# A change to a kernel

A Trainium2 kernel in raw Bass for eight cores. Each change is traced through the code before it is run; then its result is given, and at the end why.

## The inputs

From the reference program:

~~~python
D_MODEL = 1024
BATCH = 16
SEQ = 2048
DEPTH = 1
DEC_BATCH = 128
DEC_SEQ = 8
PAST_LEN = 16384
PAGE_SIZE = 128
N_HEADS = 8
QK_NOPE = 64
QK_ROPE = 32
QK_HEAD = QK_NOPE + QK_ROPE
V_HEAD = 64
Q_LORA = 384
KV_LORA = 256
ROPE_THETA = 10000.0
ATTN_SCALE = QK_HEAD ** -0.5
Q_BLOCK = 128
CONV_DIM = 512
CONV_WIDTH = 3
D_FF = int(math.ceil(8 * D_MODEL / 3 / 256)) * 256
ALPHA = (2.0 * DEPTH) ** 0.25
BETA = (8.0 * DEPTH) ** -0.25
LN_EPS = 1e-5
RMS_EPS = 1e-6
SPLITS = [Q_LORA, Q_LORA + KV_LORA, Q_LORA + KV_LORA + QK_ROPE, Q_LORA + KV_LORA + QK_ROPE + 3 * CONV_DIM]
N_IN = SPLITS[-1] + 2 * D_MODEL
def setup_inputs(seed: int = 0) -> dict:
    key = jax.random.key(seed)
    ks = jax.random.split(key, 32)
    n_pages = PAST_LEN // PAGE_SIZE
    n_pool = -(-5 * DEC_BATCH * n_pages // 4)
    L = DEPTH
    def nrm(k, shape, scale):
        return jax.random.normal(k, shape, jnp.float32) * scale
    page_table = jax.random.permutation(ks[5], n_pool)[:DEC_BATCH * n_pages].reshape(DEC_BATCH, n_pages).astype(jnp.int32)
    return {
        'x_prompt': nrm(ks[0], (BATCH, SEQ, D_MODEL), 1.0),
        'x_sample': nrm(ks[1], (DEC_BATCH, DEC_SEQ, D_MODEL), 1.0),
        'cache_kv_latent': nrm(ks[2], (L, n_pool, PAGE_SIZE, KV_LORA), 1.0),
        'cache_k_rope': nrm(ks[3], (L, n_pool, PAGE_SIZE, QK_ROPE), 1.0),
        'state_conv': nrm(ks[4], (L, DEC_BATCH, CONV_WIDTH - 1, CONV_DIM), 1.0),
        'page_table': page_table,
        'c_prompt': nrm(ks[6], (BATCH, D_MODEL), 1.0),
        'c_sample': nrm(ks[7], (DEC_BATCH, D_MODEL), 1.0),
        'w_ada': nrm(ks[8], (L, D_MODEL, 6 * D_MODEL), 0.5 * D_MODEL ** -0.5),
        'b_ada': nrm(ks[9], (L, 6 * D_MODEL), 0.01),
        'w_in': nrm(ks[10], (L, D_MODEL, N_IN), D_MODEL ** -0.5),
        'q_norm_g': 1.0 + nrm(ks[11], (L, Q_LORA), 0.01),
        'kv_norm_g': 1.0 + nrm(ks[12], (L, KV_LORA), 0.01),
        'w_uq': nrm(ks[13], (L, Q_LORA, N_HEADS * QK_HEAD), Q_LORA ** -0.5),
        'w_ukv': nrm(ks[14], (L, KV_LORA, N_HEADS, QK_NOPE + V_HEAD), KV_LORA ** -0.5),
        'w_oa': nrm(ks[15], (L, N_HEADS * V_HEAD, D_MODEL), BETA * (N_HEADS * V_HEAD) ** -0.5),
        'conv_w': nrm(ks[16], (L, CONV_WIDTH, CONV_DIM), CONV_WIDTH ** -0.5),
        'w_oc': nrm(ks[17], (L, CONV_DIM, D_MODEL), BETA * CONV_DIM ** -0.5),
        'w_o': nrm(ks[18], (L, D_MODEL, D_MODEL), BETA * D_MODEL ** -0.5),
        'ln1_g': 1.0 + nrm(ks[19], (L, D_MODEL), 0.01),
        'ln1_b': nrm(ks[20], (L, D_MODEL), 0.01),
        'w_ff1': nrm(ks[21], (L, D_MODEL, D_FF), D_MODEL ** -0.5),
        'w_ff3': nrm(ks[22], (L, D_MODEL, D_FF), D_MODEL ** -0.5),
        'w_ff2': nrm(ks[23], (L, D_FF, D_MODEL), BETA * D_FF ** -0.5),
        'ln2_g': 1.0 + nrm(ks[24], (L, D_MODEL), 0.01),
        'ln2_b': nrm(ks[25], (L, D_MODEL), 0.01),
    }
~~~

## The kernel

This version passes the check below. Parts that the changes do not touch are left out, as marked.

~~~python
import numpy as np
import ml_dtypes
from contextlib import ExitStack
import concourse.bass as bass
import concourse.mybir as mybir
from concourse.bass_utils import run_bass_kernel_spmd
F32 = mybir.dt.float32
BF16 = mybir.dt.bfloat16
I32 = mybir.dt.int32
AF = mybir.ActivationFunctionType
ALU = mybir.AluOpType
AX = mybir.AxisListType
D = 1024
NH = 8
# ... lines 15 to 19 left out
NIN = 4256
# ... lines 21 to 25 left out
PB, SB, T = 2, 16, 8
# ... lines 27 to 34 left out
NV = PB + SB
TS = 4
SW = 128 * TS
NFC = DFF // 128
NFG = NFC // 2
# ... lines 40 to 42 left out
NH2 = 3
NWR = 3
WNAMES = (("w_ada", D, 6 * D), ("w_in", D, NIN), ("w_uq", QL, NH * QKH), ("w_ukv", KVL, NH * 128), ("w_oa", NH * VH, D),
          ("w_oc", CD, D), ("w_o", D, D), ("w_ff1", D, DFF), ("w_ff3", D, DFF), ("w_ff2", DFF, D))
def build(SEQ, NPG, NPOOL):
    NST = SEQ // SW
    NS = PB * NST
# ... lines 50 to 65 left out
    wd = {n: din(n, [a, b]) for n, a, b in WNAMES}
    bada_d = din("b_ada", [1, 6 * D]); badaf_d = din("b_adaf", [128, 16])
# ... lines 68 to 77 left out
    cbT_d = dtmp("cbT_d", [NS + 1, 128, 4, SW], BF16)
    w13_d = dtmp("w13_d", [NFG, 128, 2, 8, 256], BF16); adap_d = dtmp("adap_d", [PB, 4 * D], F32); adas_d = dtmp("adas_d", [SB, T, 4 * D], F32)
    base = (nc.sbuf_base + 191) // 64 * 64
    mark = {"at": base}
    def sb(name, shape, dt=F32):
        off = mark["at"]
        n = 1
        for s in shape[1:]:
            n *= s
        mark["at"] = off + (n * (2 if dt == BF16 else 4) + 31) // 32 * 32
        assert mark["at"] <= nc.sbuf_usable_end, (name, mark["at"])
        return nc.alloc_sbuf_tensor_at("sb_" + name, list(shape), dt, offset=off)
    def sem(name):
        return es.enter_context(nc.semaphore(name))
# ... lines 92 to 127 left out
    w1_begin = mark["at"]
# ... lines 129 to 131 left out
    w_kv2 = sb("w_kv2", [128, 2, NH * 128], BF16)
    mark["at"] = kv_begin
    cb2 = sb("cb2", [128, 4, SW], BF16)
    assert mark["at"] <= w1_begin
    mark["at"] = c_end
    wada = sb("wada", [128, 8, 2 * D], BF16); cTf = sb("cTf", [128, 8, NV])
    assert mark["at"] <= c_end + NXB * TOK * LAT * 2 + 8192 + 1024 + 4096
    mark["at"] = w1_begin
    w_in1 = sb("w_in1", [128, 8, GATE0], BF16); w_uq = sb("w_uq", [128, 3, NH * QKH], BF16)
    hT = [sb(f"hT{i}", [128, 8, SW], BF16) for i in range(2)]; xr = [sb(f"xr{i}", [128, SW]) for i in range(NXR)]
    Z = sb("Z", [128, TS, CONV0])
    nb_begin = mark["at"]
    nb = sb("nb", [128, TS, KR0], BF16); nT = sb("nT", [128, 5, SW], BF16)
    krt = sb("krt", [128, TS, QKR]); krb = sb("krb", [128, TS, QKR], BF16)
    rt1 = [sb(f"rt1_{i}", [128, NH, QKR]) for i in range(2)]; rt2 = [sb(f"rt2_{i}", [128, NH, QKR]) for i in range(2)]
    qb = [sb(f"qb{i}", [128, NH, QKH], BF16) for i in range(2)]; qTp = sb("qTp", [QKH, NH, SW], BF16)
    ks_begin = mark["at"]
    Kst = sb("Kst", [QKN, NH, SW], BF16); krS = sb("krS", [QKR, 1, SW], BF16)
    vs_begin = mark["at"]
    Vst = sb("Vst", [128, NH, TS, VH + 1], BF16)
    u_begin = mark["at"]
    U = sb("U", [128, 4, 2 + SW])
    cg_begin = mark["at"]
    cg = [sb(f"cg{i}", [128, SW]) for i in range(2)]; cvt = [sb(f"cvt{i}", [128, SW]) for i in range(2)]; cbT = sb("cbT", [128, 4, SW], BF16)
    p_end = mark["at"]
    mark["at"] = vs_begin
    Us = sb("Us", [128, 4, SB, 2 + T])
    mark["at"] = nb_begin
    wukT = sb("wukT", [64, NH, KVL], BF16)
    mark["at"] = cg_begin
# ... lines 162 to 168 stand in the diff
    w_g = sb("w_g", [128, 8, 2 * D], BF16); w_oa = sb("w_oa", [128, 4, D], BF16); w_oc = sb("w_oc", [128, 4, D], BF16)
    tg_begin = mark["at"]
    TG = sb("TG", [128, 2, SW])
    mark["at"] = att_end
    wq = [sb(f"wq{i}", [128, 8, D], BF16) for i in range(2)]; badat = sb("badat", [NV, 4 * D])
    assert mark["at"] <= tg_begin
# ... lines 175 to 181 stand in the diff
    assert mark["at"] <= kv_begin - 1024
    mark["at"] = kv_begin
# ... lines 184 to 195 stand in the diff
    more_aT(att_end)
    mark["at"] = att_end
    w_f2 = sb("w_f2", [128, NFC, D], BF16); g2bc = sb("g2bc", [128, D])
    more_aT(nc.sbuf_usable_end)
    mark["at"] = b_begin
# ... lines 201 to 213 stand in the diff
    bank_out = [sem(f"bank_out{i}") for i in range(8)]
    ps_full = sem("ps_full")
    ring_at, small_at, small = [0], [0], [6, 7]
    n_full = [0]
# ... lines 218 to 229 left out
    def full(*k):
        return ps_full, filled_at[k]
    def freed(*k):
        return bank_out[bank_of[k]], freed_at[k]
    const_ld, c_ld, w1_ld, wada_ld, bada_ld = (sem(n) for n in ("const_ld", "c_ld", "w1_ld", "wada_ld", "bada_ld")); wq_ld = [sem("wq_ld0"), sem("wq_ld1")]
    ada_st = sem("ada_st"); c_silu = sem("c_silu"); adaf_rdy = sem("adaf_rdy")
    x_ld = [sem(f"x_ld{i}") for i in range(NXR)]
    hs_rdy, h_rdy, hT_st = sem("hs_rdy"), sem("h_rdy"), sem("hT_st")
    sq_rdy, sd_rdy, rinv_rdy, nb_rdy, ckv_rdy, lat_st = (sem(n) for n in ("sq_rdy", "sd_rdy", "rinv_rdy", "nb_rdy", "ckv_rdy", "lat_st"))
    krt_rdy, krb_rdy, kr_st = sem("krt_rdy"), sem("krb_rdy"), sem("kr_st")
    qnope_rdy, qr_rdy = sem("qnope_rdy"), sem("qr_rdy")
    cg_rdy, cb_st, cvo_st, us_ld, us_rdy, cvo_rdy = (sem(n) for n in ("cg_rdy", "cb_st", "cvo_st", "us_ld", "us_rdy", "cvo_rdy"))
    k_st, v_st, q_st, q_ld = sem("k_st"), sem("v_st"), sem("q_st"), [sem("q_ld0"), sem("q_ld1")]; k_ld = [sem(f"k_ld{i}") for i in range(NH)]; v_ld = [sem(f"v_ld{i}") for i in range(NH)]
    kv_ones, qrz_zero, qrz_act, qrz_dve, eps_rdy = sem("kv_ones"), sem("qrz_zero"), sem("qrz_act"), sem("qrz_dve"), sem("eps_rdy")
    nm_rdy, pv_done, o_rdy, oT_st = sem("nm_rdy"), sem("pv_done"), sem("o_rdy"), sem("oT_st")
# ... lines 245 to 251 stand in the diff
    g2_ld, ln2_ld, g1_ld = sem("g2_ld"), sem("ln2_ld"), sem("g1_ld")
    silu_rdy, mv2_rdy, lsd2_rdy, nmr2_rdy, xh2_rdy, y_rdy = (sem(n) for n in ("silu_rdy", "mv2_rdy", "lsd2_rdy", "nmr2_rdy", "xh2_rdy", "y_rdy"))
    y_st = [sem(f"y_st{i}") for i in range(NR)]; xr_ld = [sem(f"xr_ld{i}") for i in range(NR)]
    dve_step, act_step = sem("dve_step"), sem("act_step")
# ... lines 256 to 272 left out
    def chunks_of(si):
        return [(t, d) for t in range(TS) for d in range(si + 1)]
# ... lines 275 to 278 left out
    order = [b * NST + q for b in range(PB) for q in range(NST, 0, -1)]
    place = {p: i for i, p in enumerate(order)}
    heads = [(p, hh) for p in order for hh in range(NH)]
    blks = [(j, i) for j, (p, hh) in enumerate(heads) for i in range(len(blocks_of((p - 1) % NST)))]
    def last_block(j):
        return len(blocks_of((heads[j][0] - 1) % NST)) - 1
    blk_no = {ji: k for k, ji in enumerate(blks)}
    def pv_val(p, hh):
        j = place[p] * NH + hh
        return blk_no[j, last_block(j)] + 1
    def chunks_at(j, i):
        if j + 2 >= len(heads):
            return []
        cs, n = chunks_of((heads[j + 2][0] - 1) % NST), last_block(j) + 1
        return [(t, d) for c, (t, d) in enumerate(cs) if c * n // len(cs) == i]
# ... lines 294 to 297 left out
    def page_unit(i):
        return (i // (NU + 1)) * NU + i % (NU + 1) - 1
    def unit_of_page(n):
        return (n // NU) * (NU + 1) + n % NU + 1
# ... lines 302 to 308 stand in the diff
            y += 1
            while k < h0 + (h1 - h0) * y // n_yield:
                third(k)
                k += 1
        assert y == n_yield and k == h1, (y, n_yield)
    def group_a(a):
        return a // NST if a < NS else PB
    NROW = NS * TS + 1
    MERGES = [p - 1 for p in order] + [NS]
# ... lines 318 to 323 stand in the diff
        i = place[heads[blks[k][0]][0]]
        if i == 0:
            return []
        a, k0, k1 = MERGES[i - 1], step0[i] + (20 if i == 1 else 4), step0[i + 1]
# ... lines 328 to 332 left out
    def row_at(a, c):
        t = (c - 10) // 3
        return (a + 1) * TS + t if c >= 10 and c % 3 == 1 and t < TS and (a + 1) * TS + t < NROW else None
    def turned_after(a, t):
        return [n for n in ((a + 1) * TS + i for i in ((0, 1), (2,), (3,), ())[t]) if n < NROW]
    def w_use(a, g):
# ... lines 339 to 346 stand in the diff
    def pe_program(h):
        def open1(*k):
            if k[0] in SMALL:
# ... lines 350 to 375 left out
        def mm(o, lhs, rhs, KC):
            for kc in range(KC):
                m = h.matmul(o, lhs(kc), rhs(kc), start=kc == 0, stop=kc == KC - 1)
            return m
        def proj(p):
# ... lines 381 to 411 left out
            if p:
                yield
                h.wait_ge(*freed("nT", p, nt - 1))
# ... lines 415 to 434 left out
            else:
                h.wait_ge(*freed("nT", 0, 0))
# ... lines 437 to 457 left out
        def rowmax(j, t, d):
            p, hh = heads[j]
            if t == 0 and d == 0:
                if hh == 0:
                    h.wait_ge(q_ld[place[p] % 2], 16 * (place[p] // 2 + 1))
                if place[p] % NST == 0:
                    h.wait_ge(k_ld[hh], 16 * (place[p] // NST + 1))
# ... lines 465 to 472 left out
        def maxrow(j):
            h.wait_ge(nm_rdy, j + 1)
            open1("mr", j)
            o = bank_bf("mr", j)
            for t in range(TS):
                m = h.transpose(o[QKH:QKH + 2, t * 128:(t + 1) * 128], nm[j % 2][:, t, :], ident[:])
            filled(m)
        def scores(k):
# ... lines 481 to 485 left out
            if i == 0:
                h.wait_ge(*freed("mr", j))
            for kt, q0, off in blk:
                diag = kt >= k0
                w = SW - q0
                m = h.matmul(o[:, off:off + w], Kt[0:QKH + 2, hh, kt * 128:(kt + 1) * 128], qT[place[p] % 2][0:QKH + 2, hh, q0:SW], start=True, stop=not diag)
# ... lines 492 to 494 left out
        def values(k):
            j, i = blks[k]
            p, hh = heads[j]
            k0 = 4 * ((p - 1) % NST)
            if i == 0:
                h.wait_ge(v_ld[hh], 16 * (place[p] // NST + 1))
                if j:
                    h.wait_ge(o_rdy, j)
            h.wait_ge(*freed("st", k))
            for kt, q0, off in blocks_of((p - 1) % NST)[i]:
# ... lines 505 to 507 left out
            m.then_inc(pv_done, 1)
        def out_transposes(p):
            h.wait_ge(o_rdy, (place[p] + 1) * NH)
            open2("oT", p)
            o = dbl_bf("oT", p)
# ... lines 513 to 516 left out
        def gate_rows(i):
            h.wait_ge(wq_ld[i % 2], 16 * 8 * (i // 2 + 1))
            o = open2("at", i)
            for c in range(2):
# ... lines 521 to 533 stand in the diff
                    j, i = blks[k]
                    scores(k)
                    for t, d in chunks_at(j, i):
                        rowmax(j + 2, t, d)
                    if i == maxrow_at(j) and j + 1 < len(heads):
                        maxrow(j + 1)
# ... lines 540 to 545 left out
                if k >= 3 and blks[k - 3] == ((j3 := blks[k - 3][0]), last_block(j3)) and heads[j3][1] == NH - 1:
                    out_transposes(heads[j3][0])
                if k < len(blks):
                    yield
            out_transposes(order[-1])
        def sample_queries():
            h.wait_ge(*freed("qb", 0, 0))
            h.wait_ge(*freed("wuk", 1))
            for kc in range(2):
                o = open2("qa", kc)
                for hh in range(NH):
# ... lines 557 to 580 left out
        def sample_scores(i):
            pr, k = unit(i)
            if k == 0:
                if i == 0:
                    h.wait_ge(*freed("qa", 1))
                    h.wait_ge(qrz_act, 2)
                    h.wait_ge(qrz_dve, 2)
                    h.wait_ge(*freed("krT", 0))
# ... lines 589 to 597 left out
            for a in range(2):
                for kc in range(2):
                    h.wait_ge(*freed("xt", i, a, kc))
            h.wait_ge(*freed("xr", i))
# ... lines 602 to 611 left out
        def sample_weights(i):
            pr, k = unit(i)
            h.wait_ge(*freed("s", i))
# ... lines 615 to 619 left out
        def sample_values(i):
            pr, k = unit(i)
            o = open1("pv", i)
            h.wait_ge(*freed("pt", i))
# ... lines 624 to 636 left out
        def sample_out():
            h.wait_ge(*freed("ol", NPAIR - 1))
            h.wait_ge(wk_ld, 16 * 2)
            o = open1("of")
            for hh in range(NH):
                for kc in range(2):
                    m = h.matmul(o[(hh % 2) * 64:(hh % 2) * 64 + 64, (hh // 2) * 128:(hh // 2) * 128 + 128], w_kv2[:, kc, hh * 128 + QKN:(hh + 1) * 128], OLT[:, kc, hh, :],
                                 start=kc == 0, stop=kc == 1, skip_group_check=True)
            filled(m)
        def merge(a, mc, part):
# ... lines 647 to 653 stand in the diff
                o = open1("g", a, mc, part)
# ... lines 655 to 660 stand in the diff
                    h.wait_ge(*freed("oT", a + 1))
            o = open2("yy", a, mc)
            mm(o[:, 0:n], lambda kc: w_oa[:, kc, cc], lambda kc: oT[:, kc, 0:n], 4)
            filled(mm(o[:, 512:512 + n], lambda kc: w_oc[:, kc, cc], lambda kc: cb2[:, kc, 0:n], 4))
        def h2_transposes(n):
            h.wait_ge(h2_rdy, n + 1)
            open1("h2T", n)
            o = bank_bf("h2T", n)
            for j in range(8):
                m = h.transpose(o[:, j * 128:(j + 1) * 128], h2[n % NH2][:, j * 128:(j + 1) * 128], ident[:])
            filled(m)
        def out_row(n):
            a, t = rows_of(n)
            if n == 0:
                h.wait_ge(wo_ld, 16 * 8)
            if t == 0:
# ... lines 677 to 683 stand in the diff
            for t in range(tiles_a(a)):
                h.wait_ge(*freed("h2T", a * TS + t))
            for c in range(NFC):
                i, v = w_use(a, c // 2)
                if c % 2 == 0:
                    h.wait_ge(fw_ld[i], 16 * v)
                o = open2("ff", a, c)
                for f in range(2):
                    m = mm(o[:, f * 512:f * 512 + n], lambda kc: w_slot[i][:, f, kc, (c % 2) * 128:(c % 2) * 128 + 128], lambda kc: h2Tb[:, kc, 0:n], 8)
# ... lines 693 to 695 left out
        def ffn_down(a):
            if a == 0:
                h.wait_ge(f2_ld, 16 * 11)
            for t in range(tiles_a(a)):
                o = open2("f2", a, t)
                for c in range(2):
                    for k in range(NFC):
                        if t == 0 and c == 0:
                            h.wait_ge(*freed("ff", a, k))
                        m = h.matmul(o[:, c * 512:(c + 1) * 512], aT[k][:, t * 128:(t + 1) * 128], w_f2[:, k, c * 512:(c + 1) * 512], start=k == 0, stop=k == NFC - 1)
# ... lines 706 to 716 left out
        for kc in range(2):
# ... lines 718 to 722 left out
        for _ in proj(0):
# ... lines 724 to 758 left out
    def act_program(h):
# ... lines 760 to 764 left out
        def out(ins, *k):
            ins.then_inc(freed(*k)[0], 1)
            past.append(freed(*k))
        def after(n=2):
            if len(past) >= n:
                h.wait_ge(*past[-n])
        def modulate(p, kc):
            b = (p - 1) // NST
            c = 8 * p + kc
            if kc == 0:
                if p > 1:
                    h.wait_ge(*full("b", p - 2, 3))
                    h.wait_ge(hT_st, 16 * (p - 1))
# ... lines 778 to 781 left out
        def proj(p):
# ... lines 783 to 803 left out
            def gate(j):
                h.wait_ge(*full("cv", p, j))
                if j >= 2:
                    h.wait_ge(*freed("cv", p, j - 2))
                elif p:
                    h.wait_ge(*freed("cv", p - 1, j + 2))
# ... lines 810 to 831 left out
            if p:
# ... lines 833 to 835 left out
                h.wait_ge(k_st, 16 * 9 * (p - 1))
# ... lines 837 to 842 left out
                h.wait_ge(v_st, 16 * (p - 1))
# ... lines 844 to 849 left out
                yield
            for i, (what, t) in enumerate(second_half(nt)):
                if i in yields_at(nt):
                    yield
                    ahead()
                if what == "uq":
                    if t >= 2:
                        h.wait_ge(*full("qb", p, t - 2))
                    elif p:
# ... lines 859 to 863 left out
                elif what == "cv":
# ... lines 865 to 867 left out
            yield
        def maxrow(j):
            p, hh = heads[j]
            h.wait_ge(*full("mr", j))
            if place[p] > 1 and hh == 0:
                h.wait_ge(pv_done, pv_val(order[place[p] - 2], NH - 1))
# ... lines 874 to 880 stand in the diff
                blk = blocks_of((heads[j][0] - 1) % NST)[i]
                w = 1024 if len(blk) > 1 else 256
                h.wait_ge(*full("st", k))
                if k >= 3:
                    h.wait_ge(pv_done, k - 2)
                after()
                src = dbl("st", k) if len(blk) > 1 else bank("st", k)
                out(h.activation(out=PTb[k % 3][:, 0:w], in_=src[:, 0:w], func=AF.Exp, scale=SCALE), "st", k)
                if i == maxrow_at(j) and j + 1 < len(heads):
                    maxrow(j + 1)
                for part in parts_at(k):
                    merge(*part)
                yield
# ... lines 894 to 927 left out
        for _ in proj(0):
            pass
        h.wait_ge(qrz_zero, 1)
        h.wait_ge(*freed("qb", 0, 0))
# ... lines 932 to 934 left out
        for kc in range(8):
# ... lines 936 to 956 left out
        def h2_out(n):
            t = n % TS
            h.wait_ge(*full("h2T", n))
# ... lines 960 to 980 left out
        for a in range(NS + 2):
            nt = tiles_a(a - 1) if a else 0
            for c in range(NFC):
# ... lines 984 to 987 left out
                if a <= NS:
                    n = 128 * tiles_a(a)
                    h.wait_ge(*full("ff", a, c))
                    if c >= 2:
                        h.wait_ge(*freed("ff", a, c - 2))
                    elif a:
                        h.wait_ge(*freed("ff", a - 1, NFC - 2 + c))
# ... lines 995 to 1006 left out
    def dve_program(h):
# ... lines 1008 to 1012 left out
        def out(ins, *k):
            ins.then_inc(freed(*k)[0], 1)
            past.append(freed(*k))
        def after(n=2):
# ... lines 1017 to 1026 left out
        def proj(p):
# ... lines 1028 to 1030 left out
            for t in range(nt):
                if p and t == 0:
                    h.wait_ge(nb_rdy, tile0(p))
                    h.wait_ge(lat_st, 16 * p)
# ... lines 1035 to 1045 left out
            if p:
                h.wait_ge(kr_st, 16 * p)
# ... lines 1048 to 1081 left out
            if p:
                yield
                h.wait_ge(k_st, 16 * 9 * (p - 1))
# ... lines 1085 to 1125 left out
            def conv_out(j):
                if p and j == 0:
                    h.wait_ge(cb_st, 16 * p)
# ... lines 1129 to 1131 left out
            for i, (what, t) in enumerate(second_half(nt)):
# ... lines 1133 to 1138 left out
                elif what == "qb":
                    h.wait_ge(*full("qb", p, t))
                    if p > 1 and t == 0:
                        h.wait_ge(q_st, 16 * (p - 1))
# ... lines 1143 to 1152 left out
                if what == "cv" and (p == 0 or (p - 1) % NST == NST - 1):
                    if p > NST:
                        h.wait_ge(cvo_st, 16 * ((p - 1) // NST + 1))
# ... lines 1156 to 1169 left out
        def maxrow(j):
            if j >= 2:
                h.wait_ge(*full("mr", j - 2))
            m, x, g = nmx[j % 2], mx[j % 2], nm[j % 2]
            si = (heads[j][0] - 1) % NST
            if si >= 1:
                after(1)
                up(h.tensor_reduce(out=m[:, :], in_=x[:, :, 0:si + 1], axis=AX.X, op=ALU.max, negate=True))
            after(1)
            up(copy(g[:, :, 0], m[:, :]))
            after(1)
            up(h.tensor_tensor(out=g[:, :, 1], in0=m[:, :], in1=g[:, :, 0], op=ALU.subtract), nm_rdy)
        def normalise_head(j):
            p, hh = heads[j]
            a = acc[:, 0:TS * 65].rearrange("p (t e) -> p t e", e=65)
            h.wait_ge(pv_done, pv_val(p, hh))
            after()
            up(h.reciprocal(out=rl[hh % 2][:], in_=a[:, :, 64:65]))
            if place[p] and hh == 0:
                h.wait_ge(*full("oT", order[place[p] - 1]))
            after(1)
            up(mul(O[:, :, hh * VH:(hh + 1) * VH], a[:, :, 0:VH], rl[hh % 2][:].to_broadcast([128, TS, VH])), o_rdy)
        def out_copy(p):
            h.wait_ge(*full("oT", p))
            if place[p]:
                h.wait_ge(*full("yy", order[place[p] - 1] - 1, 7))
# ... lines 1196 to 1208 stand in the diff
                    for t, d in chunks_at(j, i):
                        rowmax(j + 2, t, d)
                    if i == last_block(j) and j + 2 < len(heads):
                        maxrow(j + 2)
# ... lines 1213 to 1216 left out
                if k >= 3 and blks[k - 3] == ((j3 := blks[k - 3][0]), last_block(j3)) and heads[j3][1] == NH - 1:
                    out_copy(heads[j3][0])
                if k >= 2 and blks[k - 2] == ((j2 := blks[k - 2][0]), last_block(j2)):
                    normalise_head(j2)
                if k < len(blks):
                    yield
            out_copy(order[-1])
        def gate_rows(i):
            h.wait_ge(*full("at", i))
            if i == 0:
                h.wait_ge(bada_ld, 16)
# ... lines 1228 to 1230 left out
            src, b = dbl("at", i)[0:NV], badat[:, i * D:(i + 1) * D]
            if i == 2:
                out(h.scalar_tensor_tensor(out=adst[:], in0=src, scalar=1.0, in1=b, op0=ALU.add, op1=ALU.add), "at", i)
            else:
                out(add(adst[:], src, b), "at", i)
        def merge(a, mc, part):
# ... lines 1237 to 1240 left out
            h.wait_ge(*freed("g", a, mc, 0))
            h.wait_ge(*freed("g", a, mc, 1))
# ... lines 1243 to 1246 left out
            if c >= 2:
                h.wait_ge(mT_st[c % 2], 16 * (c // 2))
# ... lines 1249 to 1324 left out
        for kc in range(2):
# ... lines 1326 to 1329 left out
        for kc in range(8):
# ... lines 1331 to 1337 left out
        for _ in proj(0):
# ... lines 1339 to 1343 left out
        for kc in range(2):
# ... lines 1345 to 1386 left out
        def residual(n):
            r = R[n % NR]
            h.wait_ge(h2_rdy, n + 1)
# ... lines 1390 to 1408 left out
        for mc in range(8):
            for part in range(3):
                merge(LAST, mc, part)
            if mc == 0:
                h.wait_ge(*full("of"))
# ... lines 1414 to 1425 left out
        for i in range(2):
            h.wait_ge(mT_st[i], 16 * (m_no(NS, 7) // 2))
# ... lines 1428 to 1458 left out
    def pool_program(h):
# ... lines 1460 to 1464 left out
        for kc in range(8):
            h.dma_start(out=wada[:, kc, :], in_=wd["w_ada"][kc * 128:(kc + 1) * 128, 0:2 * D]).then_inc(wada_ld, 16)
        for kc in range(8):
            h.dma_start(out=w_in1[:, kc, :], in_=wd["w_in"][kc * 128:(kc + 1) * 128, 0:GATE0]).then_inc(w1_ld, 16)
        for kc in range(3):
            h.dma_start(out=w_uq[:, kc, :], in_=wd["w_uq"][kc * 128:(kc + 1) * 128, :]).then_inc(w1_ld, 16)
        for kc in range(2):
            h.dma_start(out=w_kv[:, kc, :], in_=wd["w_ukv"][kc * 128:(kc + 1) * 128, :]).then_inc(w1_ld, 16)
# ... lines 1473 to 1476 left out
        weights = [(w_g, kc, wd["w_in"][kc * 128:(kc + 1) * 128, GATE0:NIN]) for kc in range(8)]
        weights += [(w, kc, wd[n][kc * 128:(kc + 1) * 128, :]) for w, n in ((w_oa, "w_oa"), (w_oc, "w_oc")) for kc in range(4)]
        def weight_load():
            w, kc, src = weights.pop(0)
            h.dma_start(out=w[:, kc, :], in_=src).then_inc(wg_ld, 16)
        casts = [(g, i) for g in range(NFG) for i in range(2)]
        def cast():
            g, i = casts.pop(0)
            src = wd["w_ff3" if i else "w_ff1"]
            h.dma_start(out=w13_d[g, :, i], in_=src.rearrange("(k p) n -> p k n", p=128)[:, :, g * 256:(g + 1) * 256]).then_inc(w13_st, 16)
        n_first = page_unit(H_PROJ // 3) + 3
        for n in range(NPU):
            pr, g = n // NU, n % NU
            j = n - n_first
            if j == 0:
                h.wait_ge(*freed("qb", NS, TS - 1))
                h.wait_ge(*freed("b", NS, 3))
                h.wait_ge(cb_st, 16 * (NS + 1))
                h.wait_ge(k_st, 16 * 9 * NS)
# ... lines 1496 to 1514 stand in the diff
            for a in range(2):
                m = 2 * n + a
                if m >= NXB:
# ... lines 1518 to 1523 stand in the diff
            cast()
# ... lines 1525 to 1535 stand in the diff
            if s is pool_step:
                n_step[0] += 1
                h.wait_ge(pool_step, n_step[0])
        h.wait_ge(ln1_ld, 32)
        for n in range(NROW):
            a, t = rows_of(n)
            if t == 0 and (a == 0 or group_a(a) != group_a(a - 1)):
                h.wait_ge(ada_ld, 32 * (group_a(a) + 1))
                step(h.tensor_tensor(out=ptmp[:], in0=G2[:], in1=ln1[:, 1, :], op=ALU.mult))
                step(h.tensor_tensor(out=B2[:], in0=B2[:], in1=ptmp[:], op=ALU.add))
                step(h.tensor_tensor(out=G2[:], in0=G2[:], in1=ln1[:, 0, :], op=ALU.mult))
            h.wait_ge(xh_rdy, n + 1)
            if n:
                h.wait_ge(h2_rdy, n)
            step(h.tensor_tensor(out=ptmp[:], in0=R[n % NR][:], in1=G2[:], op=ALU.mult))
            if n >= NH2:
                h.wait_ge(*full("h2T", n - NH2))
            step(h.tensor_tensor(out=h2[n % NH2][:], in0=ptmp[:], in1=B2[:], op=ALU.add), h2_rdy)
# ... lines 1554 to 1559 stand in the diff
        for o, i in ((ident[:], ident_d), (maskc[:], maskc_d), (maskt[:], maskt_d), (mnew[:], mnew_d), (qgbc[:], qg_d.partition_broadcast(128)),
                     (gkbc[:, 0:KVL], kvg_d.partition_broadcast(128)), (convw[:], convw_d), (ropep[:], ropep_d), (ropes[:], ropes_d), (badaf[:], badaf_d), (ptT[0:NPG, :], pt_d)):
            h.dma_start(out=o, in_=i).then_inc(const_ld, 16)
        def x_load(p):
            for kc in range(8):
# ... lines 1565 to 1567 left out
                if p:
                    src = xpT[kc * 128:(kc + 1) * 128, (p - 1) * SW:p * SW]
# ... lines 1570 to 1574 left out
        for p in range(NS + 1):
            nt, n, b = tiles(p), 128 * tiles(p), (p - 1) // NST
            r0 = (p - 1) * SW
            h.wait_ge(*hs(p, 7))
            h.dma_start(out=hT_d[spill(p), :, :, 0:n], in_=hT[p % 2][:, :, 0:n]).then_inc(hT_st, 16)
# ... lines 1580 to 1582 left out
            h.dma_start(out=krp[r0:r0 + n, :].rearrange("(t q) l -> q t l", q=128) if p else krs.rearrange("(t q) l -> q t l", q=128), in_=krt[:, 0:nt, :]).then_inc(kr_st, 16)
            h.wait_ge(ckv_rdy, tile0(p) + nt)
            h.dma_start(out=latp[r0:r0 + n, :].rearrange("(t q) l -> q t l", q=128) if p else lats.rearrange("(t q) l -> q t l", q=128), in_=Z[:, 0:nt, QL:KR0]).then_inc(lat_st, 16)
            if p:
                pos = ((p - 1) % NST) * SW
                h.wait_ge(*freed("K", p, 0))
                h.wait_ge(*freed("K", p, 1))
                h.dma_start(out=K_d[b, 0:QKN, :, pos:pos + SW], in_=Kst[:]).then_inc(k_st, 16)
                h.wait_ge(*freed("V", p, TS - 1))
                h.dma_start(out=V_d[b, :, :, pos // 128 * 65:(pos // 128 + TS) * 65], in_=Vst[:].rearrange("p h t e -> p h (t e)")).then_inc(v_st, 16)
                h.wait_ge(*freed("krT", p))
                for hh in range(NH):
                    h.dma_start(out=K_d[b, QKN:QKH, hh, pos:pos + SW], in_=krS[:, 0, :]).then_inc(k_st, 16)
            if p == 0 or (p - 1) % NST == NST - 1:
                h.wait_ge(cvo_rdy, (p - 1) // NST + 2 if p else 1)
                h.dma_start(out=convp[b] if p else convs, in_=cpo[:] if p else cso[:]).then_inc(cvo_st, 16)
            h.wait_ge(*freed("b", p, 3))
            h.dma_start(out=cbT_d[spill(p), :, :, 0:n], in_=cbT[:, :, 0:n]).then_inc(cb_st, 16)
# ... lines 1601 to 1607 stand in the diff
                h.wait_ge(pv_done, pv_val(order[i - 2], NH - 1))
            h.dma_start(out=qT[i % 2][0:QKH], in_=qT_d[order[i] - 1]).then_inc(q_ld[i % 2], 16)
        def k_load(b, hh):
            h.dma_start(out=Kt[0:QKH, hh, :], in_=K_d[b, :, hh, :]).then_inc(k_ld[hh], 16)
        def v_load(b, hh):
            h.dma_start(out=V[:, hh].rearrange("p t e -> p (t e)"), in_=V_d[b, :, hh, :]).then_inc(v_ld[hh], 16)
        def merge_load(a):
            n = 128 * tiles_a(a)
            i = MERGES.index(a)
# ... lines 1617 to 1623 stand in the diff
        def merge_store(a, mc):
            n = 128 * tiles_a(a)
            c = m_no(a, mc) - 1
            h.wait_ge(m_rdy, c + 1)
            h.dma_start(out=mT_d[a, :, mc, 0:n], in_=mTc[c % 2][:, 0:n]).then_inc(mT_st[c % 2], 16)
        def merge_done(a, mc):
            merge_store(a, mc)
            if mc == 7 and a != NS:
                merge_load(MERGES[MERGES.index(a) + 1])
        def ada_rows(g, c):
            return adap_d[g:g + 1, c * D:(c + 1) * D].partition_broadcast(128) if g < PB else adas_d[:, :, c * D:(c + 1) * D].rearrange("s t d -> (s t) d")
        def ada_store(i):
            h.wait_ge(*freed("at", i))
            h.dma_start(out=adap_d[:, i * D:(i + 1) * D], in_=adst[0:PB, :]).then_inc(ada_st, 16)
# ... lines 1638 to 1650 stand in the diff
                ada_store(ADA_AT[k - 2])
            if k:
                for a, mc, part in parts_at(k - 1):
                    if part == 2:
                        merge_done(a, mc)
            if k >= 3 and blks[k - 3] == ((j := blks[k - 3][0]), last_block(j)):
                p, hh = heads[j]
                if place[p] % NST == NST - 1 and p != order[-1]:
                    h.wait_ge(pv_done, pv_val(p, hh))
                    k_load(place[p] // NST + 1, hh)
                    v_load(place[p] // NST + 1, hh)
                if hh == NH - 1 and place[p] + 2 < NS:
                    q_load(place[p] + 2)
        for a, mc, part in parts_at(len(blks) - 1):
            if part == 2:
                merge_done(a, mc)
        def x_rows(t_, a, t):
            return t_[a * SW + t * 128:a * SW + (t + 1) * 128, :]
        def gate_row_load(g):
            h.dma_start(out=g1bc[:], in_=ada_rows(g, 0)).then_inc(g1_ld, 16)
        def rows_load(g):
            for o, c in ((B2, 1), (G2, 2)):
                h.dma_start(out=o[:], in_=ada_rows(g, c)).then_inc(ada_ld, 16)
        def out_load(a):
            n = 128 * tiles_a(a)
            for c in range(m_no(a, 6) - 1, m_no(a, 7)):
                h.wait_ge(mT_st[c % 2], 16 * (c // 2 + 1))
            if a:
                h.wait_ge(*full("wo", a * TS - 1))
            h.dma_start(out=mT[:, :, 0:n], in_=mT_d[a, :, :, 0:n]).then_inc(mT_ld, 16)
# ... lines 1681 to 1686 left out
            h.dma_start(out=x_rows(yp, a, t) if a < NS else ys, in_=R[n % NR][:]).then_inc(y_st[n % NR], 16)
        def w_load(a, g):
            i, v = w_use(a, g)
            h.dma_start(out=w_slot[i][:], in_=w13_d[g]).then_inc(fw_ld[i], 16)
# ... lines 1691 to 1701 stand in the diff
            row_load(n)
# ... lines 1703 to 1711 stand in the diff
            row_load(n)
        out_load(1)
        h.dma_start(out=g2bc[:], in_=ada_rows(0, 3)).then_inc(g2_ld, 16)
        for i in range(2):
            h.dma_start(out=ln2[i][:], in_=lnd[2 + i].partition_broadcast(128)).then_inc(ln2_ld, 16)
        for a in range(NS + 2):
            nprev = tiles_a(a - 1) if a else 0
            new = 0 < a <= NS and group_a(a) != group_a(a - 1)
            for c in range(NFC):
# ... lines 1721 to 1723 left out
                g = c // 2 + NWR
                if c % 2 and a < NS:
                    h.wait_ge(*full("ff", a, c))
                    w_load(a + g // NFG, g % NFG)
# ... lines 1728 to 1733 stand in the diff
                if c % 2 == 0 and 4 <= c < 4 + 2 * nprev:
                    n = (a - 1) * TS + (c - 4) // 2
                    if n + NR < NROW:
                        h.wait_ge(y_st[n % NR], 16 * (n // NR + 1))
                        row_load(n + NR)
            if a + 2 <= NS:
                out_load(a + 2)
                if group_a(a + 2) != group_a(a + 1):
                    h.wait_ge(mv_rdy, (a + 2) * TS)
                    gate_row_load(group_a(a + 2))
                    h.wait_ge(h2_rdy, (a + 2) * TS)
# ... lines 1745 to 1757 stand in the diff
        @block.tensor
        def _(h):
            pe_program(h)
        @block.scalar
        def _(h):
            act_program(h)
        @block.vector
        def _(h):
            dve_program(h)
        @block.gpsimd
        def _(h):
            pool_program(h)
        @block.sync
        def _(h):
# ... lines 1772 to 1780 left out
def run(inputs, SEQ, NPG, NPOOL, PAST):
    key = (SEQ, NPG, NPOOL)
    if key not in _CACHE:
        _CACHE[key] = build(SEQ, NPG, NPOOL)
# ... lines 1785 to 1831 left out
def kernel(**inputs):
    SEQ = inputs["x_prompt"].shape[1]
# ... lines 1834 to 1836 left out
~~~

## The check

Each version is built for the chip and then run in the instruction-level simulator with its race detector on. The run must end, and the outputs must be finite and agree with the reference within bounds. A version can fail by a data race, a semaphore race, a deadlock, NaN or inf, wrong values, a read of memory that it has not written, or a refusal by the build. The simulator fills memory that was never written with NaN and refuses most reads of bytes that still belong to an earlier tile.

## Change 1, to the kernel above

~~~diff
--- before.py
+++ after.py
@@ -162,7 +162,12 @@
     junk = [sb(f"junk{i}", [128, SW], BF16) for i in range(2)]
     mark["at"] = w1_begin
     Kt = sb("Kt", [QKH + 2, NH, SEQ], BF16); V = sb("V", [128, NH, NTS, VH + 1], BF16)
-    mark["at"] = max(mark["at"], w1_begin + 49408)
+    k_end = mark["at"]
+    w_o = []
+    for kc in range(8):
+        mark["at"] = w1_begin + kc * SEQ * 2 + SEQ
+        w_o.append(sb(f"w_o{kc}", [128, D], BF16))
+    mark["at"] = max(k_end, w1_begin + 49408)
     qT = [sb(f"qT{i}", [QKH + 2, NH, SW], BF16) for i in range(2)]
     PTb = [sb(f"PTb{i}", [128, 2 * SW], BF16) for i in range(3)]; O = sb("O", [128, TS, NH * VH], BF16); oT = sb("oT", [128, 4, SW], BF16)
     att_end = mark["at"]
@@ -175,7 +180,8 @@
     mark["at"] = tg_begin
     adst = sb("adst", [NV, D])
     mark["at"] = c_end
-    w_o = sb("w_o", [128, 8, D], BF16)
+    g1bc = sb("g1bc", [128, D]); g_begin = mark["at"]; G2 = sb("G2", [128, D]); B2 = sb("B2", [128, D]); tmp = sb("tmp", [128, D])
+    m_at = mark["at"]
     mT = sb("mT", [128, 8, SW], BF16)
     r_begin = mark["at"]
     R = [sb(f"R{i}", [128, D]) for i in range(NR)]; ptmp = sb("ptmp", [128, D])
@@ -184,12 +190,24 @@
     ln2 = [sb("ln2g", [128, D])]
     assert mark["at"] <= w1_begin
     mark["at"] = w1_begin
-    tmp = sb("tmp", [128, D]); h2 = [sb(f"h2_{i}", [128, D], BF16) for i in range(NH2)]
-    g1bc = sb("g1bc", [128, D]); g_begin = mark["at"]; G2 = sb("G2", [128, D]); B2 = sb("B2", [128, D]); ln1 = sb("ln1", [128, 2, D])
-    h2Tb = sb("h2Tb", [128, 8, SW], BF16); w_fs = [sb(f"w_fs{i}", [128, 2, 8, 256], BF16) for i in range(NWR)]; SIL = [sb(f"SIL{i}", [128, SW]) for i in range(2)]
-    assert mark["at"] <= att_end - 8192
+    holes = [w1_begin + kc * SEQ * 2 for kc in range(8)]
+    def hole(i, name, dt):
+        mark["at"] = holes[i]
+        t = sb(name, [128, D] if dt == BF16 else [128, SW], dt)
+        assert mark["at"] <= holes[i] + SEQ
+        return t
+    h2 = [hole(i, f"h2_{i}", BF16) for i in range(NH2)]
+    SIL = [hole(NH2 + i, f"SIL{i}", F32) for i in range(2)]
+    aT = [None] * 6
+    for i in range(3):
+        mark["at"] = holes[NH2 + 2 + i]
+        aT[2 * i], aT[2 * i + 1] = sb(f"aT{2 * i}", [128, SW], BF16), sb(f"aT{2 * i + 1}", [128, SW], BF16)
+        assert mark["at"] <= holes[NH2 + 2 + i] + SEQ
+    mark["at"] = w1_begin + NH * SEQ * 2
+    ln1 = sb("ln1", [128, 2, D])
+    h2Tb = sb("h2Tb", [128, 8, SW], BF16); w_fs = [sb(f"w_fs{i}", [128, 2, 8, 256], BF16) for i in range(NWR)]
+    assert mark["at"] <= att_end - 4096
     ln2 += [sb("ln2b", [128, D])]
-    aT = []
     def more_aT(end):
         while len(aT) < NFC and mark["at"] + 2 * SW <= end:
             aT.append(sb(f"aT{len(aT)}", [128, SW], BF16))
@@ -201,13 +219,15 @@
     more_aT(c_end)
     assert len(aT) == NFC
     mark["at"] = c_end
-    w_fo = [sb(f"w_fo{i}", [128, 2, 8, 256], BF16) for i in range(2)]
-    w_fm = sb("w_fm", [128, 2, 8, 256], BF16)
+    mark["at"] = g_begin
+    w_fo = [sb("w_fg", [128, 2, 8, 256], BF16)]
+    mark["at"] = m_at
+    w_fo.append(sb("w_fm", [128, 2, 8, 256], BF16))
     mark["at"] = r_begin + 4 * D
-    w_fr = sb("w_fr", [128, 2, 8, 256], BF16)
-    mark["at"] = g_begin
-    w_fg = sb("w_fg", [128, 2, 8, 256], BF16)
-    w_slot = w_fs + w_fo + [w_fm, w_fr, w_fg]
+    w_fo.append(sb("w_fr", [128, 2, 8, 256], BF16))
+    mark["at"] = w1_begin
+    w_fo.append(sb("w_fk", [128, 2, 8, 256], BF16))
+    w_slot = w_fs + w_fo
     pair = [es.enter_context(nc.psum_tensor(f"ps_pair{i}", [128, 1024], F32)) for i in range(3)]
     one = [es.enter_context(nc.psum_tensor(f"ps_one{i}", [128, 512], F32)) for i in range(2)]
     acc = one[1]
@@ -245,7 +265,7 @@
     xb_ld = [sem(f"xb_ld{i}") for i in range(NXB)]
     s_negm, s_corr, s_ol = sem("s_negm"), sem("s_corr"), sem("s_ol")
     wg_ld, wk_ld, v_ones, wo_ld, ln1_ld, ada_ld = (sem(n) for n in ("wg_ld", "wk_ld", "v_ones", "wo_ld", "ln1_ld", "ada_ld"))
-    hc_ld, oT_ld, mT_st, mT_ld = sem("hc_ld"), sem("oT_ld"), [sem("mT_st0"), sem("mT_st1")], sem("mT_ld")
+    hc_ld, cc_ld, oT_ld, mT_st, mT_ld = sem("hc_ld"), sem("cc_ld"), sem("oT_ld"), [sem("mT_st0"), sem("mT_st1")], sem("mT_ld")
     m_rdy, mv_rdy, lsd_rdy, nmr_rdy, xh_rdy = (sem(n) for n in ("m_rdy", "mv_rdy", "lsd_rdy", "nmr_rdy", "xh_rdy"))
     h2_rdy, pool_step, gb_rdy = sem("h2_rdy"), sem("pool_step"), sem("gb_rdy")
     w13_st = sem("w13_st"); fw_ld = [sem(f"fw_ld{i}") for i in range(len(w_slot))]; f2_ld = sem("f2_ld")
@@ -302,7 +322,8 @@
     N_THIRD = 3 * NUNIT
     H_PROJ = 3 * (NUNIT * 60 // 136)
     Y_PROJ = 19 * NS
-    Y_ATT = 6 + len(blks)
+    Y_PRE = 16
+    Y_ATT = Y_PRE + len(blks)
     def weave(steps, third, h0, h1, n_yield):
         y, k = 0, h0
         for _ in steps:
@@ -318,6 +339,7 @@
     LAST = MERGES[NS - 1]
     step0 = [blk_no[i * NH, 0] for i in range(NS)] + [len(blks)]
     ADA_AT = {20: 0, 28: 1, 44: 2, 52: 3}
+    QUARTER_AT = (0, 1, 2, 3, 6, 7, 8, 9)
     def m_no(a, mc):
         return 8 * MERGES.index(a) + mc + 1
     def parts_at(k):
@@ -339,8 +361,8 @@
         if a < NS or g < 3:
             k = NFG * a + g
             return k % NWR, k // NWR + 1
-        if g < 7 or g == NFG - 1:
-            return NWR + min(g - 3, 4), 1
+        if g < 7:
+            return NWR + g - 3, 1
         k = NFG * a + g - 4
         return k % NWR, k // NWR + 1
     SMALL = ("krT", "qb", "mr", "xr", "pt", "pv", "ol", "h2T")
@@ -521,13 +543,14 @@
                 m = mm(o[0:NV, c * 512:(c + 1) * 512], lambda kc: cTs[:, kc, :], lambda kc: wq[i % 2][:, kc, c * 512:(c + 1) * 512], 8)
             filled(m)
         def attention():
-            for _ in range(4):
+            for _ in range(8):
                 yield
             h.wait_ge(kv_ones, 16)
             for j in range(2):
-                for t, d in chunks_of((order[0] - 1) % NST):
+                for i, (t, d) in enumerate(chunks_of((order[0] - 1) % NST)):
                     rowmax(j, t, d)
-                yield
+                    if i % 4 == 3:
+                        yield
             maxrow(0)
             for k in range(len(blks) + 2):
                 if k < len(blks):
@@ -647,7 +670,7 @@
             n = 128 * tiles_a(a)
             cc = slice(mc * 128, (mc + 1) * 128)
             if mc == 0 and part == 0:
-                h.wait_ge(hc_ld, 32 * (MERGES.index(a) + 1))
+                h.wait_ge(hc_ld, 16 * (MERGES.index(a) + 1))
                 if a == MERGES[0]:
                     h.wait_ge(wg_ld, 16 * 16)
             if part < 2:
@@ -655,6 +678,7 @@
                 filled(mm(o[:, 0:n], lambda kc: w_g[:, kc, part * D + mc * 128:part * D + (mc + 1) * 128], lambda kc: hT2[:, kc, 0:n], 8))
                 return
             if mc == 0:
+                h.wait_ge(cc_ld, 16 * (MERGES.index(a) + 1))
                 if a == NS:
                     h.wait_ge(oT_ld, 16)
                 else:
@@ -677,7 +701,7 @@
                 h.wait_ge(mT_ld, 16 * (a + 1))
             o = open2("wo", n)
             for c in range(2):
-                m = mm(o[:, c * 512:(c + 1) * 512], lambda kc: mT[:, kc, t * 128:(t + 1) * 128], lambda kc: w_o[:, kc, c * 512:(c + 1) * 512], 8)
+                m = mm(o[:, c * 512:(c + 1) * 512], lambda kc: mT[:, kc, t * 128:(t + 1) * 128], lambda kc: w_o[kc][:, c * 512:(c + 1) * 512], 8)
             filled(m)
         def ffn_up(a):
             n = 128 * tiles_a(a)
@@ -874,7 +898,7 @@
             after()
             out(h.copy(out=qT[place[p] % 2][QKH:QKH + 2, hh, :], in_=bank_bf("mr", j)[QKH:QKH + 2, 0:SW]), "mr", j)
         def attention():
-            for _ in range(6):
+            for _ in range(Y_PRE):
                 yield
             maxrow(0)
             for k, (j, i) in enumerate(blks):
@@ -1196,13 +1220,15 @@
             after()
             out(copy(oT[:].rearrange("p c (t q) -> p t c q", q=128), dbl_bf("oT", p).rearrange("p (t c q) -> p t c q", c=4, q=128)), "oT", p)
         def attention():
-            for _ in range(4):
+            for _ in range(8):
                 yield
             for j in range(2):
-                for t, d in chunks_of((order[0] - 1) % NST):
+                for i, (t, d) in enumerate(chunks_of((order[0] - 1) % NST)):
                     rowmax(j, t, d)
-                maxrow(j)
-                yield
+                    if i == 15:
+                        maxrow(j)
+                    if i % 4 == 3:
+                        yield
             for k in range(len(blks) + 2):
                 if k < len(blks):
                     j, i = blks[k]
@@ -1496,19 +1522,6 @@
                 h.wait_ge(v_st, 16 * NS)
                 h.wait_ge(q_st, 16 * NS)
                 h.wait_ge(cvo_st, 16 * (PB + 1))
-            if j in (0, 1, 5, 7):
-                i = (0, 1, 5, 7).index(j)
-                if i >= 2:
-                    h.wait_ge(*full("at", i - 2))
-                for kc in range(8):
-                    h.dma_start(out=wq[i % 2][:, kc, :], in_=wd["w_ada"][kc * 128:(kc + 1) * 128, (2 + i) * D:(3 + i) * D]).then_inc(wq_ld[i % 2], 16)
-            elif j >= 12 and weights:
-                if j == 12:
-                    h.wait_ge(*freed("at", 3))
-                for _ in range(4):
-                    weight_load()
-            elif j >= 12 and casts:
-                cast()
             if 2 * n == NXB:
                 h.wait_ge(cvo_st, 16)
                 h.memset(Vst[:, :, :, VH:VH + 1], 1.0).then_inc(v_ones, 1)
@@ -1518,6 +1531,19 @@
                     h.wait_ge(*full("pv", unit_of_page((m - NXB) // 2)))
                 h.indirect_dma_start(out=Xb[m % NXB][:, :], out_offset=None, in_=pool_d[g][:, :],
                                      in_offset=bass.IndirectOffsetOnAxis(ap=ptT[0:NPG, 2 * pr + a:2 * pr + a + 1], axis=0)).then_inc(xb_ld[m % NXB], 16)
+            if j in QUARTER_AT:
+                i, half = QUARTER_AT.index(j) // 2, QUARTER_AT.index(j) % 2
+                if i >= 2 and half == 0:
+                    h.wait_ge(*full("at", i - 2))
+                for kc in range(4 * half, 4 * half + 4):
+                    h.dma_start(out=wq[i % 2][:, kc, :], in_=wd["w_ada"][kc * 128:(kc + 1) * 128, (2 + i) * D:(3 + i) * D]).then_inc(wq_ld[i % 2], 16)
+            elif j >= 12 and weights:
+                if j == 12:
+                    h.wait_ge(*freed("at", 3))
+                for _ in range(min(3, len(weights))):
+                    weight_load()
+            elif j >= 12 and casts:
+                cast()
         while weights:
             weight_load()
         while casts:
@@ -1525,11 +1551,9 @@
         h.wait_ge(*full("pv", unit_of_page(NPU - 3)))
         for kc in range(2):
             h.dma_start(out=w_kv2[:, kc, :], in_=wd["w_ukv"][kc * 128:(kc + 1) * 128, :]).then_inc(wk_ld, 16)
-        h.wait_ge(o_rdy, NS * NH)
-        h.wait_ge(*full("oT", order[-1]))
-        h.wait_ge(*freed("of"))
+        h.wait_ge(pv_done, pv_val(order[NS - 3], NH - 1))
         for kc in range(8):
-            h.dma_start(out=w_o[:, kc, :], in_=wd["w_o"][kc * 128:(kc + 1) * 128, :]).then_inc(wo_ld, 16)
+            h.dma_start(out=w_o[kc][:], in_=wd["w_o"][kc * 128:(kc + 1) * 128, :]).then_inc(wo_ld, 16)
         n_step = [0]
         def step(ins, s=pool_step):
             ins.then_inc(s, 1)
@@ -1554,6 +1578,7 @@
             if n == TS - 1:
                 h.wait_ge(*full("yy", NS, 7))
                 for k in range(11):
+                    h.wait_ge(*full("ff", 0, k))
                     h.dma_start(out=w_f2[:, 2 * k:2 * k + 2, :], in_=wd["w_ff2"].rearrange("(k p) n -> p k n", p=128)[:, 2 * k:2 * k + 2, :]).then_inc(f2_ld, 16)
     def sp_program(h):
         h.dma_start(out=cTf[:], in_=cT_d).then_inc(c_ld, 16)
@@ -1601,7 +1626,7 @@
             if p:
                 h.wait_ge(*freed("qb", p, TS - 1))
                 h.dma_start(out=qT_d[p - 1], in_=qTp[:]).then_inc(q_st, 16)
-        for st, v in ((hT_st, NS + 1), (lat_st, NS + 1), (kr_st, NS + 1), (cb_st, NS + 1), (cvo_st, PB + 1), (q_st, NS), (k_st, 9 * NS), (v_st, NS)):
+        for st, v in ((hT_st, NS + 1), (lat_st, NS + 1), (kr_st, NS + 1), (q_st, NS - 1), (k_st, 9 * (NS - 1)), (v_st, NS - 1)):
             h.wait_ge(st, 16 * v)
         def q_load(i):
             if i > 1:
@@ -1617,7 +1642,7 @@
             if i:
                 h.wait_ge(*full("yy", MERGES[i - 1], 7))
             h.dma_start(out=hT2[:, :, 0:n], in_=hT_d[a, :, :, 0:n]).then_inc(hc_ld, 16)
-            h.dma_start(out=cb2[:, :, 0:n], in_=cbT_d[a, :, :, 0:n]).then_inc(hc_ld, 16)
+            h.dma_start(out=cb2[:, :, 0:n], in_=cbT_d[a, :, :, 0:n]).then_inc(cc_ld, 16)
             if a == NS:
                 h.wait_ge(oT_st, 16)
                 h.dma_start(out=oT[:, :, 0:n], in_=oT_d).then_inc(oT_ld, 16)
@@ -1638,13 +1663,15 @@
             h.dma_start(out=adas_d[:, :, i * D:(i + 1) * D], in_=adst[PB:NV, :].unsqueeze(1).to_broadcast([SB, T, D])).then_inc(ada_st, 16)
         h.dma_start(out=Kt[QKH:QKH + 2].rearrange("p h k -> p (h k)"), in_=ones_d).then_inc(kv_ones, 16)
         q_load(0)
-        h.dma_start(out=badat[:], in_=bada_d[:, 2 * D:6 * D].partition_broadcast(NV)).then_inc(bada_ld, 16)
         k_load(0, 0)
         for hh in range(NH):
             if hh + 1 < NH:
                 k_load(0, hh + 1)
             v_load(0, hh)
         q_load(1)
+        for st, v in ((cb_st, NS + 1), (cvo_st, PB + 1), (q_st, NS), (k_st, 9 * NS), (v_st, NS)):
+            h.wait_ge(st, 16 * v)
+        h.dma_start(out=badat[:], in_=bada_d[:, 2 * D:6 * D].partition_broadcast(NV)).then_inc(bada_ld, 16)
         merge_load(MERGES[0])
         for k in range(len(blks)):
             if k - 2 in ADA_AT:
@@ -1691,11 +1718,14 @@
         h.wait_ge(o_rdy, NS * NH)
         for i in range(2):
             h.dma_start(out=ln1[:, i, :], in_=lnd[i].partition_broadcast(128)).then_inc(ln1_ld, 16)
-        gate_row_load(0)
-        rows_load(0)
+        h.wait_ge(w13_st, 16 * 2 * NFG)
+        for g in range(NWR):
+            w_load(0, g)
         merge_store(LAST, 0)
         h.wait_ge(*freed("of"))
         h.dma_start(out=oT_d, in_=oTs[:]).then_inc(oT_st, 16)
+        gate_row_load(0)
+        rows_load(0)
         out_load(0)
         h.wait_ge(oT_st, 16)
         for n in range(TS):
@@ -1703,9 +1733,6 @@
         for mc in range(1, 8):
             merge_store(LAST, mc)
         merge_load(NS)
-        h.wait_ge(w13_st, 16 * 2 * NFG)
-        for g in range(NWR):
-            w_load(0, g)
         for mc in range(8):
             merge_store(NS, mc)
         for n in range(TS, NR):
@@ -1728,6 +1755,9 @@
                 if c % 2 and a == NS and g + 4 < NFG - 1:
                     h.wait_ge(*full("ff", a, c))
                     w_load(a, g + 4)
+                if c == 15 and a == NS:
+                    h.wait_ge(*full("ff", a, c))
+                    w_load(a, NFG - 1)
                 if c % 2 == 1 and 3 <= c < 3 + 2 * nprev:
                     n = (a - 1) * TS + (c - 3) // 2
                     y_store(n)
@@ -1745,13 +1775,14 @@
                     rows_load(group_a(a + 2))
             if a == NS - 1:
                 h.wait_ge(*full("wo", NROW - 1))
-                for g in (3, 4, 5):
-                    w_load(NS, g)
+                h.wait_ge(h2_rdy, NROW)
+                w_load(NS, 3)
+                w_load(NS, 4)
                 for n in ((NS - 2) * TS + 1, (NS - 2) * TS + 2):
                     h.wait_ge(y_st[n % NR], 16 * (n // NR + 1))
+                w_load(NS, 5)
+                h.wait_ge(*full("h2T", NROW - 1))
                 w_load(NS, 6)
-                h.wait_ge(h2_rdy, NROW)
-                w_load(NS, NFG - 1)
         for i in range(NR):
             h.wait_ge(y_st[i], 16 * ((NROW - i + NR - 1) // NR))
     with nc.Block() as block:
~~~

### Trace

1. Hunks in order.
 - `w_o` becomes eight tiles in the upper half of each Kt head; qT stays at the larger of `k_end` and +49408.
 - At c_end: g1bc, G2, B2, tmp, then mT and R.
 - h2, SIL and aT0–5 go into the lower Kt halves. ln1, h2Tb and w_fs follow Kt; the limit moves from `att_end - 8192` to `att_end - 4096`.
 - The last FFN slots are re-placed and `w_use` changes for g = 10.
 - `cc_ld` is split from `hc_ld`.
 - `Y_PRE` is 16, with new yields in PE, ACT and DVE.
 - Pool reorders the wq quarters, weights and casts; w_o loads after an earlier attention step; w_f2 loads gain waits on ff.
 - SP moves store waits, starts K and q loads earlier, moves `w_load(0, g)` earlier, and reorders the final loads.

2. Sizes: one Kt head is 2048 * 2 = 4096 bytes. `w_o[kc]` is at kc * 4096 + 2048 and holds 2048 bytes, ending exactly at the next head. Kt is 32768 bytes and V is 8 * 16 * 65 * 2 = 16640, so `k_end` is +49408, the old minimum. qT, PTb and O therefore do not move.

3. Is w_o written over live keys? `order` is 4, 3, 2, 1, 8, 7, 6, 5. The wait is `pv_val(order[NS - 3], NH - 1)`, the last head of p = 7. The remaining p = 6 and p = 5 read keys 0..1023 and 0..511, the lower halves. The second-batch `k_load` writes whole heads, but `rowmax` waited on `k_ld` before p = 8, and those matmuls precede the awaited `pv_done`. The TensorE page states that matmuls complete in program order. It closes.

4. Holes: h2_0..2 take heads 0..2, SIL heads 3..4 (512 * 4 = 2048), and aT pairs heads 5..7 (2 * 1024). Pool writes h2 after `ln1_ld` 32, which SP issues after `o_rdy` NS*NH. Every `o_rdy` follows `pv_done`, so Kt is dead. These close too.

5. Offsets after Kt, relative to w1_begin: ln1 32768..40960, h2Tb 40960..49152, w_fs0 ..57344, w_fs1 ..65536, w_fs2 65536..73728. The attention side: qT0 49408..57600, qT1 ..65792, PTb ..71936, O 71936..76032, oT 76032..80128 = att_end. The new assertion, 73728 <= 76032, holds. But w_fs2 now covers the first 1792 bytes of O: all of `O[:, 0, :]` and 768 bytes of `O[:, 1, :]`. The old limit, 71936, kept `w_fs` off O.

6. What orders the write of w_fs2 after the last read of O? The reader is PE's `out_transposes(order[-1])`, which begins with `h.wait_ge(o_rdy, (place[p] + 1) * NH)`, here 64, and transposes O into "oT". SP runs `h.wait_ge(o_rdy, NS * NH)`, also 64, loads ln1, then `h.wait_ge(w13_st, 16 * 2 * NFG)` and `w_load(0, g)` for g = 0, 1, 2. `w_use(0, 2)` gives slot 2. The `w_load` body is printed and contains only the DMA. Both sides start from the same o_rdy value, so that wait orders the DVE writes of O before each, but not the PE read before the DMA write.

7. Could `w13_st` supply the order? Its 22 increments come from Pool's `cast()`, which runs from about j = 18. Pool's printed waits there concern, among others, pages, `freed("at", 3)` and stores; none names `full("oT", order[-1])`. The casts may have landed long before. Pool used to wait for that event before w_o; this wait is removed, and it never ordered SP.

8. Could an earlier SP wait cover it? The last parts before `o_rdy` belong to MERGES[6], and `merge_load(LAST)` waits for `full("yy", MERGES[6], 7)`. PE issues that merge inside the attention steps, ahead of the final `out_transposes(order[-1])`, which comes after the last yield. Nothing there implies the transposes finished. `merge_store(LAST, 0)`, whose m_rdy does follow oT, is now after the w_loads; formerly they followed the stores for mc 1..7 and `merge_load(NS)`. The moved loads lost that implied order. This is an unordered DMA write against a PE read of SBUF. The DMA's fixed cost of about 2 us may hide it in values, but it is not an order.

9. The other bytes under w_fs: w_fs0 touches V's last 256 bytes and qT0, w_fs1 touches qT0 and qT1, and w_fs2 touches qT1 and PTb. All these readers precede the last `pv_done`, which precedes o_rdy 64. Only O fails.

10. SP's early wait `k_st, 9 * (NS - 1)`: can p = 8's increments meet it? ACT and DVE wait `k_st, 16 * 9 * (p - 1)` = 1008 before refilling for p = 8, and SP's stores wait for both `freed("K", 8, ...)`. So p = 7 has landed before any p = 8 store is issued. ACT's v_st and DVE's q_st waits do the same. The loads read batch 0, stored at p <= 4. Kt lies within w_in1 (8 * 2208 * 2 = 35328 bytes), whose PE readers are over after `freed("b", 8, 3)`. badat is deferred until the remaining store waits. These close.

11. Yields: PE and DVE make 8 + 2 * 4 = 16 before the blocks, and ACT makes `Y_PRE` = 16. With `cc_ld`, each load has one 16 per merge, and PE waits for cb2 before the "yy" product. The quarters still give 8 DMAs per wq tile. These counts agree.

12. Last group: g = 3..6 take slots 3..6. g = 7, 8, 9, 10 give k = 91..94, slots 1, 2, 0, 1 and v = 31, 31, 32, 32. The g = 10 load waits for ff c = 15, the last reader of g = 7 in slot 1. w_fk covers h2_0, h2_1, w_o0 and w_o1, and is loaded after the last "wo" and last "h2T". w_fg waits for h2_rdy NROW. These close.

13. Pool at n = 3 now waits for `full("ff", 0, k)` up to k = 10. Whether PE needs row 4's h2 before then depends on the final PE loop, which is left out; a deadlock cannot be decided. g1bc and its neighbours at c_end load after `freed("of")`, so sample data is finished.

14. Ranking: the missing order on O is certain from printed lines and comes at the end of attention, before any FFN wait. A deadlock in step 13 is only possible and would be met later at run time. The forecast is a race between the `w_load(0, 2)` write and the final O transposes.

Verdict before the run: it fails with a data race (chance of passing: 7 in 100).

### Result

The version failed with a data race.

~~~text
RaceCondition: Single-core race (core 0)
WRITE(sb_w_fs2_206) without proper synchronization with prior op READ(sb_O_166) which is PE instruction #19002, but this WRITE is only synchronized with PE instructions through #18996. The current op is SDMA packets on HWDGE queue of SP (qSPDynamicHW) engines 0,1,2,3,4,5,6,7,8,9,10,11,12,13,14,15 (#338 on engine 0).
Prior Instruction I-24301 :  PE Matmult out=[dt.bfloat16@ps_pair0_set+640:[[2048, 128], [1, 128]]] in=[dt.bfloat16@sb_ident_43_set:[[128, 128], [1, 128]], dt.bfloat16@sb_O_166_set+640:[[2048, 128], [1, 128]]] start_tensor_calc=True stop_tensor_calc=True is_transpose=True tile_size=(128, 128) tile_position=(0, 0) 
Current Instruction I-49085 :  SP DMACopy out=[dt.bfloat16@sb_w_fs2_206_set:[[4096, 128], [1, 4096]]] in=[dt.bfloat16@w13_d_set+1048576:[[4096, 128], [1, 4096]]] queue=qSPDynamicHW mode=Copy oob_is_err=True cce_op=AluOpType.bypass single_packet=False ant_dge_precooked=True  update:S[fw_ld2]+=16
~~~

## Trying a fix

Step 6 found this. WRITE(sb_w_fs2_206), the SP DMA, is `w_load(0, 2)`. PE #19002 is a transpose reading O from element 640, bytes 1280..1535 per partition, below the 1792 shared bytes. #18996, the last PE instruction ordered before the write, is too early; SP needs full("oT", order[-1]).

~~~diff
--- before.py
+++ after.py
@@ -1720,4 +1720,5 @@
             h.dma_start(out=ln1[:, i, :], in_=lnd[i].partition_broadcast(128)).then_inc(ln1_ld, 16)
         h.wait_ge(w13_st, 16 * 2 * NFG)
+        h.wait_ge(*full("oT", order[-1]))
         for g in range(NWR):
             w_load(0, g)
~~~

The awaited count is raised by the last transpose out of O, so all reads of O precede the three loads, which stay in their new early place. PE reaches that point without needing a store or load that SP issues later, so the wait should not deadlock, and no bytes move. The remaining risk is a fault hidden behind the race, above all the Pool waits for ff 0..10 at row 3 or another re-placed tile. Chance of passing: 77 in 100.

The patched version passed the check.

The run confirms that the wait closes the reported race and that no further fault showed; the patched version was not run on a chip. It is a cure, and the early load order stays. It is wider than this race needs: the loads of `w_fs0` and `w_fs1`, which do not touch O, wait too, so the wait could stand before `w_load(0, 2)` alone (not run). The forecast that PE needs nothing SP issues later rested partly on left-out lines.

## Why change 1 failed

A semaphore value that starts two readers or writers orders neither behind the other; the overwriting DMA must wait for the last read's completion, or for something ordered after it. This comes from the code and the message. Before the change the bound kept `w_fs2` off O, and the loads also came after the stores of the `LAST` merge and after `merge_load(NS)`. A chip has no other order between this DMA and PE and could transpose overwritten bytes, though timing might hide it (not run).

The trace in hindsight. The forecast was right. Steps 5 and 6 decided the case and hold, and steps 7 and 8 rightly excluded the other orders. The step 13 doubt, Pool's `full("ff", 0, k)` waits, rested on left-out lines; the patched version keeps them and ends, which settles it for the simulator.

To carry over. When a move lets a later-phase buffer reach an older one, or the load of such a buffer is issued earlier, list the older buffer's last readers. When another engine makes those reads, the load must be ordered after their completion, by a wait for it or for a later event that implies it, because the semaphore that lets a reader start says nothing about its end.
